# A change to a kernel

A Trainium2 kernel in Tile. Each change is traced through the code before it is run; then its result is given, and at the end why.

## The inputs

From the reference program:

~~~python
D_MODEL = 1024
BATCH = 1
SEQ = 512
DEPTH = 2
EPS = 1e-6
DA_HEADS = 8
DA_QK_DIM = 64
DA_V_DIM = 2 * DA_QK_DIM
DA_WIDTH = DA_HEADS * DA_V_DIM
Q_BLOCK = 128
ML_HEADS = 4
ML_QK_DIM = 128
ML_V_DIM = 256
ML_WIDTH = ML_HEADS * ML_V_DIM
ML_CHUNK = 128
CONV_WIDTH = 4
SG_GROUPS = 8
SG_CHUNK = 128
SG_WIDTH = 2 * D_MODEL
SG_GROUP_DIM = SG_WIDTH // SG_GROUPS
EVEN_SIZES = (
    DA_HEADS * 2 * DA_QK_DIM,
    DA_HEADS * 2 * DA_QK_DIM,
    DA_WIDTH,
    DA_WIDTH,
    2 * ML_HEADS * ML_QK_DIM,
    ML_WIDTH,
    ML_HEADS,
    ML_HEADS,
    ML_WIDTH,
    ML_WIDTH,
)
EVEN_IN = sum(EVEN_SIZES)
ODD_SIZES = (SG_WIDTH, SG_WIDTH, SG_WIDTH)
ODD_IN = sum(ODD_SIZES)
DEPTH_2 = 1
N_META = 16
CONV_WIDTH_2 = 3
D_CONV = D_MODEL
CONV_GROUPS = 16
SB_HEAD_DIM = 64
SB_HEADS = 16
D_ATTN = SB_HEADS * SB_HEAD_DIM
N_BRANCH = 2
D_IN = 3 * D_CONV + 3 * D_ATTN + N_BRANCH * D_MODEL
D_FF = 2816
RMS_EPS = 1e-6
_drawn_inputs = setup_inputs
def setup_inputs(seed=0):
    out = dict(first_inputs(seed))
    for name, value in second_inputs(seed + 1).items():
        if name != "x":
            out[name + "_2"] = value
    return out
def setup_inputs(seed=0):
    import zlib
    import numpy as np
    out = dict(_drawn_inputs(seed))
    spreads = {}
    factors = {'l0_b_igate': 64.0,
     'l0_conv_b': 3.16,
     'l0_lambda_q2': 5.565,
     'l0_lambda_k2': 27.493,
     'b_gate_2': 8.0,
     'l0_lambda_q1': 64.0,
     'l0_lambda_k1': 64.0}
    for name, (base, spread) in spreads.items():
        noise = np.random.default_rng([zlib.crc32(name.encode()), seed]).standard_normal(out[name].shape)
        drawn = base * np.exp(spread * noise) if base else spread * noise
        out[name] = __import__('jax').numpy.asarray(drawn.astype(out[name].dtype))
    for name, factor in factors.items():
        out[name] = (out[name] * factor).astype(out[name].dtype)
    return out
~~~

## The kernel

This version passes the check below. Parts that the changes do not touch are left out, as marked.

~~~python
from contextlib import ExitStack
import concourse.bass as bass
import concourse.tile as tile
from concourse import mybir
from concourse._compat import with_exitstack
F32 = mybir.dt.float32
F32R = mybir.dt.float32r
BF16 = mybir.dt.bfloat16
AF = mybir.ActivationFunctionType
ALU = mybir.AluOpType
AX = mybir.AxisListType
PSUM = bass.MemoryType.PSUM
EPS = 1e-6
MARK = lambda n: None
NEG = -1.0e30
SET_LN_EXP = 6
SET_GELU = 11
SET_SIGMOID = 2
NBANK = {"mm": 3, "at": 5}
D = 1024
S = 512
KT = 8
META = 16
L2 = 528
Q0 = 12
NQ = 516
HQ = 258
FF = 2816
@with_exitstack
def kernel_body(ctx: ExitStack, tc: tile.TileContext, a, out):
    nc = tc.nc
    V, A, G, T = nc.vector, nc.scalar, nc.gpsimd, nc.tensor
    pp = ctx.enter_context(tc.tile_pool(name="pp", bufs=1, space=PSUM))
    dr = ctx.enter_context(tc.tile_pool(name="dr", bufs=1, space=bass.MemoryType.DRAM))
    const = ctx.enter_context(tc.tile_pool(name="const", bufs=1))
    xsp = ctx.enter_context(tc.tile_pool(name="xsp", bufs=18))
    wrp = ctx.enter_context(tc.tile_pool(name="wrp", bufs=3))
    wsp = ctx.enter_context(tc.tile_pool(name="wsp", bufs=3))
    nrm = ctx.enter_context(tc.tile_pool(name="nrm", bufs=1))
    def load_set(set_id):
        ins = mybir.InstLoadActFuncSet(
            name=nc.get_next_instruction_name(), act_func_set_id=set_id,
            engine=mybir.EngineType.Activation, ins=[], outs=[])
        tc.keep_in_program_order(A.add_instruction(ins))
    def pst(tag, n=512, name="ps"):
        return pp.tile([128, n], F32, tag=tag, name=name, bufs=NBANK[tag])
    def split(src, hi, lo):
        A.copy(hi, src)
        V.tensor_tensor(lo, src, hi.bitcast(F32), op=ALU.subtract)
    def split_scaled(src, sc, hi, lo):
        A.activation(hi, src, AF.Copy, scale=sc)
        V.scalar_tensor_tensor(lo, src, sc, hi.bitcast(F32), op0=ALU.mult, op1=ALU.subtract)
    def load_w(w, k0, nk, c0, ncol):
        raw = wrp.tile([128, nk, ncol], F32, tag="wraw", name="wraw")
        nc.sync.dma_start(raw, w[k0 * 128:(k0 + nk) * 128, c0:c0 + ncol].rearrange("(k p) c -> p k c", p=128))
        return raw
    def split_w(raw, pool=None, tag=""):
        pool = pool or wsp
        sh = list(raw.shape)
        hi = pool.tile(sh, F32R, tag="whi" + tag, name="whi")
        lo = pool.tile(sh, F32R, tag="wlo" + tag, name="wlo")
        split(raw, hi, lo)
        return hi, lo
    def mm3(ps, ah, al, bh, bl, first, last, **kw):
        T.matmul(ps, lhsT=ah, rhs=bh, start=first, stop=False, **kw)
        T.matmul(ps, lhsT=ah, rhs=bl, start=False, stop=False, **kw)
        T.matmul(ps, lhsT=al, rhs=bh, start=False, stop=last, **kw)
    def w_cols(w, c0, n):
        for c in range(c0, c0 + n, 128):
            yield split_w(load_w(w, 0, KT, c, 128))
    def proj(wt, xs, c0, n):
        ps = pst("mm", n)
        wh, wl = wt
        for k in range(KT):
            mm3(ps, wh[:, k, :], wl[:, k, :], xs[k][0][:, c0:c0 + n], xs[k][1][:, c0:c0 + n], k == 0, k == KT - 1)
        return ps
    def ctile(shape, dt=F32, name="c"):
        return const.tile(shape, dt, tag=name, name=name)
    MARK('init')
    load_set(SET_LN_EXP)
    ones = ctile([128, 128], name="ones")
    G.memset(ones, 1.0)
    ident = ctile([128, 128], name="ident")
    G.affine_select(ident, ones, pattern=[[1, 128]], compare_op=ALU.is_equal, fill=0.0, base=0, channel_multiplier=-1)
    identb = ctile([128, 128], BF16, name="identb")
    A.copy(identb, ident)
    epsc = ctile([128, 1], name="epsc")
    G.memset(epsc, EPS)
    onesr = ctile([128, 128], F32R, name="onesr")
    A.copy(onesr, ones)
    def mask(name, n, base, cm, step, op, fill):
        m = ctile([128, n], BF16, name=name)
        with tc.tile_pool(name="scr_" + name, bufs=1) as scr:
            f = scr.tile([128, n], F32, name="f")
            G.memset(f, 0.0)
            G.affine_select(f, f, pattern=[[step, n]], compare_op=op, fill=fill, base=base, channel_multiplier=cm)
            A.copy(m, f)
        return m
    m_qs = mask("m_qs", 128, 0, 1, -1, ALU.is_ge, NEG)
    m_sq = mask("m_sq", 128, 0, 1, -1, ALU.is_gt, NEG)
    m_mt = mask("m_mt", META, Q0, 1, -1, ALU.is_gt, NEG)
# ... lines 102 to 109 left out
    def pv(name, i):
        c = col0[name] + i
        return pcol[:, c:c + 1]
    hd = dr.tile([KT, 128, L2], F32, name="hd")
    h = [None] * KT
    def new_h(pool):
        for i in range(KT):
            h[i] = pool.tile([128, L2], F32, tag=f"h{i}", name=f"h{i}")
    def load_h(pool, c0, n):
        new_h(pool)
        for i in range(KT):
            G.dma_start(h[i][:, c0:c0 + n], hd[i][:, c0:c0 + n])
    def save_h(i, c0, n):
        G.dma_start(hd[i][:, c0:c0 + n], h[i][:, c0:c0 + n])
    def new_xs():
        return (xsp.tile([128, L2], F32R, tag="xs", name="xh"), xsp.tile([128, L2], F32R, tag="xs", name="xl"))
    def make_xs(i, gname, c0, n, st):
        xh, xl = new_xs()
        hs = h[i][:, c0:c0 + n]
        split_scaled(hs, pv(gname, i), xh[:, :n], xl[:, :n])
        if i == 0:
            st["acc"] = nrm.tile([128, L2], F32, tag="acc", name="acc")
            G.tensor_tensor(st["acc"][:, :n], hs, hs, op=ALU.mult)
        else:
            sq = nrm.tile([128, L2], F32, tag="sq", name="sq", bufs=2)
            A.activation(sq[:, :n], hs, AF.Square)
            G.tensor_tensor(st["acc"][:, :n], st["acc"][:, :n], sq[:, :n], op=ALU.add)
        return xh, xl
    def rsqrt_rows(ps, dst, width):
        A.activation(dst, ps, AF.Ln, scale=1.0 / width, bias=epsc[:, 0:1])
        A.activation(dst, dst, AF.Exp, scale=-0.5)
    def stats_bc(acc, n, width):
        r = nrm.tile([128, L2], F32, tag="rbc", name="rbc")
        step = n if n <= 512 else n // 2
        for o in range(0, n, step):
            ps = pst("at", step, "ps_st")
            T.matmul(ps, lhsT=ones, rhs=acc[:, o:o + step], start=True, stop=True)
            rsqrt_rows(ps, r[:, o:o + step], width)
        return r
    def stats_tok(acc, width):
        ps = pst("at", 4, "ps_rt")
        for t in range(4):
            T.matmul(ps[:, t:t + 1], lhsT=acc[:, t * 128:(t + 1) * 128], rhs=ones[:, 0:1], start=True, stop=True)
        r = nrm.tile([128, 4], F32, tag="rtok", name="rtok")
        rsqrt_rows(ps, r, width)
        return r
    def sigmoid_exp(d, pool, tag, bufs, n):
        s = pool.tile([128, n], F32, tag=tag, name="sg", bufs=bufs)
        V.tensor_scalar(s, d, -80.0, None, op0=ALU.max)
        A.activation(s, s, AF.Exp, scale=-1.0)
        A.activation(s, s, AF.Ln, bias=1.0)
        A.activation(s, s, AF.Exp, scale=-1.0)
        return s
    def post_norm(yo, acc, c0, n, gname, nxt):
        r = stats_bc(acc, n, D)
        for i in range(KT):
            V.scalar_tensor_tensor(yo[i][:, :n], yo[i][:, :n], pv(gname, i), r[:, :n], op0=ALU.mult, op1=ALU.mult)
            V.tensor_tensor(h[i][:, c0:c0 + n], h[i][:, c0:c0 + n], yo[i][:, :n], op=ALU.add)
            nxt(i)
    def evac_y(ps_list, i, st, yt=None):
        if yt is None:
            yt = xsp.tile([128, L2], F32, tag="xs", name="yo")
        o = 0
        if i == 0:
            st["acc"] = nrm.tile([128, L2], F32, tag="acc", name="acc2")
        for ps in ps_list:
            m = ps.shape[-1]
            A.copy(yt[:, o:o + m], ps)
            if i == 0:
                A.activation(st["acc"][:, o:o + m], ps, AF.Square)
            else:
                sq = nrm.tile([128, L2], F32, tag="sq", name="sq", bufs=2)
                A.activation(sq[:, :m], ps, AF.Square)
                V.tensor_tensor(st["acc"][:, o:o + m], st["acc"][:, o:o + m], sq[:, :m], op=ALU.add)
            o += m
        return yt
    def out_proj(w, nk, y, st):
        yo = []
        for tags in (("at",) * 4, ("mm", "mm", "mm", "at")):
# ... lines 189 to 202 left out
    st = {}
    with tc.tile_pool(name="start", bufs=1) as sp:
        xt = []
        for t in range(4):
            x_t = sp.tile([128, D], F32, tag=f"xt{t}", name=f"xt{t}")
            nc.sync.dma_start(x_t, a["x"][0, t * 128:(t + 1) * 128, :])
            xt.append(x_t)
        prow = [sp.tile([128, 128], F32, tag=f"prow{i}", name=f"prow{i}") for i in range(2)]
# ... lines 211 to 233 left out
        xs = []
# ... lines 235 to 241 left out
        mt = sp.tile([META, D], F32, tag="meta", name="mt")
        A.dma_start(mt, a["meta_tokens_2"])
        psm = pp.tile([128, KT, META], F32, tag="at", name="ps_m", bufs=5)
# ... lines 245 to 249 left out
        lam4 = sp.tile([1, 4, 64], F32, tag="lam4", name="lam4")
        for i, nm in enumerate(("l0_lambda_q1", "l0_lambda_q2", "l0_lambda_k1", "l0_lambda_k2")):
            A.dma_start(lam4[:, i, :], a[nm].rearrange("(o c) -> o c", o=1))
        lam2 = sp.tile([1, 2, 64], F32, tag="lam2", name="lam2")
        V.tensor_tensor(lam2, lam4[:, 0:2, :], lam4[:, 2:4, :], op=ALU.mult)
        lamr = sp.tile([1, 4], F32, tag="lamr", name="lamr")
# ... lines 256 to 259 left out
        ps = pst("at", 4, "ps_lam")
# ... lines 261 to 271 left out
        rt = stats_tok(st["acc"], D)
    def tok_proj(w, c0, xs):
        halves = [split_w(load_w(w, k, 4, c0, 256)) for k in (0, 4)]
        for t in range(4):
            ps = pst("mm", 256, "ps_v")
            for k in range(KT):
                wh, wl = halves[k // 4]
                c = slice(t * 128, (t + 1) * 128)
                mm3(ps, xs[k][0][:, c], xs[k][1][:, c], wh[:, k % 4, :], wl[:, k % 4, :], k == 0, k == KT - 1)
            yield t, ps
    w = a["l0_w_in"]
    with ExitStack() as l0:
        yp = l0.enter_context(tc.tile_pool(name="y0", bufs=1))
        y = [yp.tile([128, S], F32, tag=f"y{i}", name=f"y{i}") for i in range(16)]
        with tc.tile_pool(name="l0", bufs=1) as lp:
            def lt(tag, bufs=1, n=S, dt=F32, p=128, name=None):
                return lp.tile([p, n] if isinstance(n, int) else [p] + list(n), dt, tag=tag, name=name or tag, bufs=bufs)
            def v_proj(c0):
                vh = lt("vh", 2, (4, 256), F32R)
                vl = lt("vl", 2, (4, 256), F32R)
                for t, ps in tok_proj(w, c0, xs):
                    split_scaled(ps, rt[:, t:t + 1], vh[:, t, :], vl[:, t, :])
                return vh, vl
            def silu_gate(ps):
                z = lt("t", 2)
                V.tensor_tensor(z, ps, rb, op=ALU.mult)
                sg = sigmoid_exp(z, lp, "sg", 3, S)
                G.tensor_tensor(sg, sg, z, op=ALU.mult)
                return sg
# ... lines 301 to 352 left out
            V.tensor_copy(acol, ps)
            def row_bc(src, hd_, masked=False):
                ps = pst("at", S, "ps_bc")
                T.matmul(ps, lhsT=sel[:, hd_, :], rhs=src, start=True, stop=not masked)
                if masked:
                    T.matmul(ps, lhsT=identb, rhs=m_st.rearrange("p a b -> p (a b)"), start=False, stop=True)
                return ps
            def qk_proj(c0, ti, nm):
                ps = proj(next(w_cols(w, c0, 128)), xs, 0, S)
                t_ = lt("t", 2)
# ... lines 363 to 519 left out
        with tc.tile_pool(name="h1", bufs=1) as hp:
# ... lines 521 to 525 left out
            def nxt(i):
                xs.append(make_xs(i, "l1_pre_g", META, S, st2))
                save_h(i, META, S)
# ... lines 529 to 532 left out
    rt = stats_tok(st2["acc"], D)
    load_set(SET_GELU)
    with ExitStack() as l1:
        yp = l1.enter_context(tc.tile_pool(name="y1", bufs=1))
        y = [yp.tile([128, S], F32, tag=f"y{i}", name=f"y{i}") for i in range(16)]
        with tc.tile_pool(name="l1", bufs=1) as lp:
            def lt(tag, bufs=1, n=S, dt=F32, p=128, name=None):
                return lp.tile([p, n] if isinstance(n, int) else [p] + list(n), dt, tag=tag, name=name or tag, bufs=bufs)
# ... lines 541 to 562 left out
            for g in range(8):
# ... lines 564 to 591 left out
                for m in range(2):
# ... lines 593 to 595 left out
                    A.activation(th, z, AF.Tanh, scale=0.5)
                    V.scalar_tensor_tensor(th, th, 1.0, z, op0=ALU.add, op1=ALU.mult)
                    V.scalar_tensor_tensor(y[2 * g + m], th, 0.5, vs[m], op0=ALU.mult, op1=ALU.mult)
        MARK('L1out')
        with tc.tile_pool(name="h2", bufs=1) as hp:
            load_h(hp, 0, L2)
            st = {}
            yo = out_proj(a["l1_w_out"], 16, y, st)
            load_set(SET_LN_EXP)
            st2 = {}
            xs = []
            def nxt(i):
                xs.append(make_xs(i, "g_pre_mix_2", 0, L2, st2))
                save_h(i, 0, L2)
            post_norm(yo, st["acc"], META, S, "l1_post_g", nxt)
    w = a["w_in_2"][0]
    with ExitStack() as b2:
        my = b2.enter_context(tc.tile_pool(name="my", bufs=1))
        rb = stats_bc(st2["acc"], L2, D)
        load_set(SET_SIGMOID)
        def proj2(wt, xs, c0, hn):
            return [proj(wt, xs, c0, hn), proj(wt, xs, c0 + hn, hn)]
        def evac_r(pss, c0, hn, dst):
            for i, ps in enumerate(pss):
                V.tensor_tensor(dst[:, i * hn:(i + 1) * hn], ps, rb[:, c0 + i * hn:c0 + (i + 1) * hn], op=ALU.mult)
        def yot():
            return [my.tile([128, NQ], F32R, tag="yo", name="yo", bufs=16) for _ in range(2)]
        part = [my.tile([128, NQ], F32, tag=f"part{i}", name=f"part{i}") for i in range(KT)]
        mx = tc.alloc_tile_pool(name="mx", bufs=1)
        def mt_(tag, bufs=1, n=NQ, dt=F32, p=128):
            return mx.tile([p, n] if isinstance(n, int) else [p] + list(n), dt, tag=tag, name=tag, bufs=bufs)
        MARK('MXconv')
        yc = []
        bw, cw, hw = (w_cols(w, o, D) for o in (0, 1024, 2048))
        for m in range(KT):
            cc = mt_("t1", 2, L2)[:, :NQ]
            evac_r(proj2(next(cw), xs, Q0, HQ), Q0, HQ, cc)
            hc = mt_("t2", 2)
            evac_r(proj2(next(hw), xs, Q0, HQ), Q0, HQ, hc)
            G.tensor_tensor(cc, cc, hc, op=ALU.mult)
            V.tensor_scalar(hc, cc, pv("conv_w_mix_2", 16 + m), None, op0=ALU.mult)
            for tp in (1, 2):
                V.scalar_tensor_tensor(hc[:, tp:], cc[:, :NQ - tp], pv("conv_w_mix_2", (2 - tp) * 8 + m), hc[:, tp:],
                                       op0=ALU.mult, op1=ALU.add)
            bt = mt_("t3", 1, L2)[:, :NQ]
            evac_r(proj2(next(bw), xs, Q0, HQ), Q0, HQ, bt)
            V.tensor_tensor(bt, bt, hc, op=ALU.mult)
            yh, yl = yot()
            split(bt, yh, yl)
            yc.append((yh, yl))
        def gated(gate_c0, bi, wp, src, emit):
            gw = w_cols(w, gate_c0, D)
            pw = w_cols(wp, 0, D)
            for m in range(KT):
                gt = mt_("t1", 2, L2)[:, :NQ]
                evac_r(proj2(next(gw), xs, Q0, HQ), Q0, HQ, gt)
                A.activation(gt, gt, AF.Sigmoid, bias=pv("b_gate_2", bi * 8 + m))
                emit(m, proj2(next(pw), src, 0, HQ), gt)
        def emit_conv(m, pss, sg):
            for i, ps in enumerate(pss):
                V.tensor_tensor(part[m][:, i * HQ:(i + 1) * HQ], ps, sg[:, i * HQ:(i + 1) * HQ], op=ALU.mult)
        MARK('MXpc')
        gated(6144, 0, a["w_proj_conv_2"][0], yc, emit_conv)
        MARK('MXatt')
        vbuf = []
        for i in range(2):
            t4 = [mt_(f"v{i}{p}", 1, (4, 256), F32R) for p in "hl"]
            t1 = [mt_(f"vm{i}{p}", 1, 256, F32R, META) for p in "hl"]
            for x_ in t4 + t1:
                G.memset(x_.bitcast(F32), 0.0)
            vbuf.append((t4, t1))
        ot = []
        kw, vw, qw = (w_cols(w, o, D) for o in (4096, 5120, 3072))
        for m in range(KT):
            kt = mt_("t1", 2, L2)
            evac_r(proj2(next(kw), xs, 0, 264), 0, 264, kt)
            kh, kl = mt_("kh", 2, L2, F32R), mt_("kl", 2, L2, F32R)
            split(kt, kh, kl)
            qt = mt_("t2", 2)
            evac_r(proj2(next(qw), xs, Q0, HQ), Q0, HQ, qt)
            qh, ql = mt_("qh", 2, NQ, F32R), mt_("ql", 2, NQ, F32R)
            split_scaled(qt, 0.125, qh, ql)
            vt = mt_("t3", 1, L2)
            evac_r(proj2(next(vw), xs, 0, 264), 0, 264, vt)
            (vh, vl), (vmh, vml) = vbuf[m % 2]
            ps = pst("at", S, "ps_vt").rearrange("p (a b) -> p a b", a=4)
            for b in range(4):
                T.transpose(ps[:, b, :], vt[:, META + b * 128:META + (b + 1) * 128], ident)
            pm = pst("at", 128, "ps_vm")
            T.transpose(pm[:META, :], vt[:, :META], ident)
            for hh in range(2):
                sc = slice(hh * 64, hh * 64 + 64)
                dc = slice(hh * 192, hh * 192 + 64)
                split(ps[:, :, sc], vh[:, :, dc], vl[:, :, dc])
                split(pm[:META, sc], vmh[:, dc], vml[:, dc])
            po = pst("at", S, "ps_o")
            first = True
            amts = []
            for hh in range(2):
                pr = slice(64 * hh, 64 * hh + 64)
                vc = slice(hh * 128, hh * 128 + 128)
                pa = pst("at", S, "ps_am")
                for qb in range(4):
                    n = 128 * (qb + 1)
                    nk = META + n
                    qs = slice(4 + 128 * qb, 4 + n)
                    ps = pst("at", S, "ps_z")
                    fc = mt_("fc", 3, 530)
                    bt = mt_("bt", 3, L2)
                    if nk <= S:
                        parts = [(ps, 0, nk)]
                    else:
                        parts = [(pst("at", META, "ps_zm"), 0, META), (ps, META, n)]
                    for p_, k0, kn in parts:
                        has_diag = k0 + kn == nk
                        mm3(p_[:, :kn], qh[pr, qs], ql[pr, qs], kh[pr, k0:k0 + kn], kl[pr, k0:k0 + kn], True, not has_diag)
                        if has_diag:
                            T.matmul(p_[:, kn - 128:kn], lhsT=identb, rhs=m_sq, start=False, stop=True)
                        A.activation(fc[:, k0:k0 + kn], p_[:, :kn], AF.Sigmoid, scale=-1.0)
                        A.activation(bt[:, k0:k0 + kn], p_[:, :kn], AF.Sigmoid)
                    G.memset(fc[:, nk:nk + 1], 1.0)
                    V.tensor_tensor_scan(out=fc[:, nk - 1::-1], data0=fc[:, nk - 1::-1], data1=fc[:, nk - 1::-1],
                                         initial=1.0, op0=ALU.mult, op1=ALU.bypass)
                    V.tensor_tensor(bt[:, :nk], bt[:, :nk], fc[:, 1:nk + 1], op=ALU.mult)
                    pt = pst("at", S, "ps_aT")
                    for s in range(qb + 1):
                        T.transpose(pt[:, s * 128:(s + 1) * 128], bt[:, META + s * 128:META + (s + 1) * 128], ident)
                    T.transpose(pa[:META, qb * 128:n], bt[:, :META], ident)
                    ah, al = mt_("ah", 2, S, F32R), mt_("al", 2, S, F32R)
                    split(pt[:, :n], ah[:, :n], al[:, :n])
                    for s in range(qb + 1):
                        ss = slice(s * 128, (s + 1) * 128)
                        mm3(po[:, qb * 128:n], vh[:, s, vc], vl[:, s, vc], ah[:, ss], al[:, ss], first, False,
                            skip_group_check=True)
                        first = False
                amh, aml = mt_("amh", 1, S, F32R, META), mt_("aml", 1, S, F32R, META)
                split(pa[:META, :], amh, aml)
                mm3(po, vmh[:, vc], vml[:, vc], amh, aml, False, hh == 1, skip_group_check=True)
            fm, bm = mt_("fm", 1, (2, META + 1)), mt_("bm", 1, (2, META))
            G.memset(fm[:, :, META:META + 1], 1.0)
            for hh in range(2):
                pr = slice(64 * hh, 64 * hh + 64)
                zm = pst("at", META, "ps_zq")
                mm3(zm, qh[pr, 0:128], ql[pr, 0:128], kh[pr, :META], kl[pr, :META], True, False)
                T.matmul(zm, lhsT=identb, rhs=m_mt, start=False, stop=True)
                A.activation(fm[:, hh, :META], zm, AF.Sigmoid, scale=-1.0)
                A.activation(bm[:, hh, :], zm, AF.Sigmoid)
            for hh in range(2):
                V.tensor_tensor_scan(out=fm[:, hh, META - 1::-1], data0=fm[:, hh, META - 1::-1],
                                     data1=fm[:, hh, META - 1::-1], initial=1.0, op0=ALU.mult, op1=ALU.bypass)
            V.tensor_tensor(bm, bm, fm[:, :, 1:], op=ALU.mult)
            pa = pst("at", 8, "ps_aq")
            for hh in range(2):
                T.transpose(pa[:META, hh * 4:hh * 4 + 4], bm[0:4, hh, :], ident[0:4, 0:4])
            aqh, aql = mt_("aqh", 1, 8, F32R, META), mt_("aql", 1, 8, F32R, META)
            split(pa[:META, :], aqh, aql)
            pq = pst("at", 4, "ps_oq")
            for hh in range(2):
                vc = slice(hh * 128, hh * 128 + 128)
                mm3(pq, vmh[:, vc], vml[:, vc], aqh[:, hh * 4:hh * 4 + 4], aql[:, hh * 4:hh * 4 + 4], hh == 0, hh == 1)
            oh, ol = yot()
            split(pq, oh[:, :4], ol[:, :4])
            split(po, oh[:, 4:], ol[:, 4:])
            ot.append((oh, ol))
        def emit_attn(m, pss, sg):
            for i, ps in enumerate(pss):
                s_ = slice(i * HQ, (i + 1) * HQ)
                V.tensor_tensor(sg[:, s_], ps, sg[:, s_], op=ALU.mult)
            G.tensor_tensor(part[m], part[m], sg, op=ALU.add)
        MARK('MXpa')
        gated(7168, 1, a["w_proj_attn_2"][0], ot, emit_attn)
        MARK('MXout')
        mg = []
        for m in range(KT):
            xh, xl = new_xs()
            split(part[m], xh[:, :NQ], xl[:, :NQ])
            mg.append((xh, xl))
        st = {}
        yo = []
        load_set(SET_LN_EXP)
        mx.release()
        mx_h = b2.enter_context(tc.tile_pool(name="h3", bufs=1))
        load_h(mx_h, Q0, NQ)
        ow = w_cols(a["w_out_2"][0], 0, D)
        for m in range(KT):
            yo.append(evac_y(proj2(next(ow), mg, 0, HQ), m, st, part[m]))
        st2 = {}
        xs = []
        def nxt(i):
            xs.append(make_xs(i, "g_pre_ffn_2", Q0, NQ, st2))
            save_h(i, Q0, NQ)
        post_norm(yo, st["acc"], Q0, NQ, "g_post_mix_2", nxt)
        rb = stats_bc(st2["acc"], NQ, D)
    MARK('FFup')
    load_set(SET_GELU)
    with ExitStack() as ff:
        fp = ff.enter_context(tc.tile_pool(name="fp", bufs=2))
        act = [fp.tile([128, S], F32, tag=f"act{i}", name=f"act{i}", bufs=1) for i in range(22)]
        gpb = fp.tile([128, D], F32, tag="gpb", name="gpb", bufs=1)
        wu = a["w_up_gate_2"][0]
        uw, gw = w_cols(wu, 0, FF), w_cols(wu, FF, FF)
        for m in range(22):
            wt = next(uw)
            u = fp.tile([128, NQ], F32, tag="u", name="u")
            for i in range(2):
                ps = proj(wt, xs, i * HQ, HQ)
                V.tensor_tensor(u[:, i * HQ:(i + 1) * HQ], ps, rb[:, i * HQ:(i + 1) * HQ], op=ALU.mult)
            cv = fp.tile([128, S], F32, tag="cv", name="cv")
# ... lines 804 to 811 left out
        ht = [fp.tile([128, D], F32, tag=f"ht{t}", name=f"ht{t}", bufs=1) for t in range(4)]
        for i in range(KT):
            hl = fp.tile([128, S], F32, tag="hl", name="hl")
# ... lines 815 to 820 left out
        for i in range(2):
            grow = nrm.tile([128, L2], F32, tag="sq", name="grow", bufs=2)
# ... lines 823 to 830 left out
        pss = [[pst(next(tags), S, "ps_d") for _ in range(2)] for _ in range(4)]
        def down(k, t, ah, al, wh, wl):
            for i in range(2):
                cs = slice(i * 512, (i + 1) * 512)
                mm3(pss[t][i], ah[:, t * 128:(t + 1) * 128], al[:, t * 128:(t + 1) * 128], wh[:, cs], wl[:, cs],
                    k == 0, k == 21)
# ... lines 837 to 847 left out
        for t in range(4):
            for k, *ops in held:
                down(k, t, *ops)
            sq = nrm.tile([128, L2], F32, tag="sq", name="sq", bufs=2)[:, :S]
            ss = fp.tile([128, 3], F32, tag="ss", name="ss")
# ... lines 853 to 856 left out
            for i in range(2):
                cs = slice(i * 512, (i + 1) * 512)
                o_ = fp.tile([128, S], F32, tag="u", name="o_")
# ... lines 860 to 862 left out
_INS = [
# ... lines 864 to 869 left out
def kernel(**inputs):
# ... lines 871 to 875 left out
    for name in _INS:
        arr = _np.ascontiguousarray(inputs[name])
        arrays[f"in_{name}_dram"] = arr
        aps[name] = nc.dram_tensor(f"in_{name}_dram", arr.shape, mybir.dt.from_np(arr.dtype), kind="ExternalInput").ap()
    out = nc.dram_tensor("out_0_dram", (1, S, D), F32, kind="ExternalOutput").ap()
# ... lines 881 to 885 left out
~~~

## The check

Each version is built for the chip and then run in the instruction-level simulator with its race detector on. The run must end, and the outputs must be finite and agree with the reference within bounds. A version can fail by a data race, a semaphore race, a deadlock, NaN or inf, wrong values, a read of memory that it has not written, or a refusal by the build. The simulator fills memory that was never written with NaN and refuses most reads of bytes that still belong to an earlier tile. Tile gives a tile its slot at its first write; tiles of one tag take their slots in the order in which the code first writes them, while other ready work may be reordered; a deadlock over slots is found when the kernel is built.

## Change 1, to the kernel above

~~~diff
--- before.py
+++ after.py
@@ -97,8 +97,6 @@
             A.copy(m, f)
         return m
     m_qs = mask("m_qs", 128, 0, 1, -1, ALU.is_ge, NEG)
-    m_sq = mask("m_sq", 128, 0, 1, -1, ALU.is_gt, NEG)
-    m_mt = mask("m_mt", META, Q0, 1, -1, ALU.is_gt, NEG)
     vecs = [
         ("l0_pre_g", 8), ("l0_conv_w", 32), ("l0_conv_b", 8), ("l0_da_head_g", 1), ("l0_ml_head_g", 2),
         ("l0_post_g", 8), ("l1_pre_g", 8), ("l1_sg_norm_g", 16), ("l1_post_g", 8), ("g_pre_mix_2", 8),
@@ -612,158 +610,268 @@
     with ExitStack() as b2:
         my = b2.enter_context(tc.tile_pool(name="my", bufs=1))
         rb = stats_bc(st2["acc"], L2, D)
-        load_set(SET_SIGMOID)
         def proj2(wt, xs, c0, hn):
             return [proj(wt, xs, c0, hn), proj(wt, xs, c0 + hn, hn)]
         def evac_r(pss, c0, hn, dst):
             for i, ps in enumerate(pss):
                 V.tensor_tensor(dst[:, i * hn:(i + 1) * hn], ps, rb[:, c0 + i * hn:c0 + (i + 1) * hn], op=ALU.mult)
-        def yot():
-            return [my.tile([128, NQ], F32R, tag="yo", name="yo", bufs=16) for _ in range(2)]
-        part = [my.tile([128, NQ], F32, tag=f"part{i}", name=f"part{i}") for i in range(KT)]
+        def tt(tag, bufs):
+            return my.tile([128, L2], F32, tag=tag, name=tag, bufs=bufs)
+        MARK('MXatt')
+        of = [my.tile([128, NQ], F32, tag=f"of{i}", name=f"of{i}") for i in range(KT)]
+        mx = tc.alloc_tile_pool(name="mxa", bufs=1)
+        def mt_(tag, bufs=1, n=S, dt=F32, p=128):
+            return mx.tile([p, n] if isinstance(n, int) else [p] + list(n), dt, tag=tag, name=tag, bufs=bufs)
+        MR = 48
+        xsm = [mt_("xm" + p, 1, (KT, MR), F32R) for p in "hl"]
+        accm = mt_("accm", 1, MR)
+        for x_ in xsm:
+            G.memset(x_.bitcast(F32), 0.0)
+        G.memset(accm, 1.0)
+        for r in (0, 32):
+            G.tensor_copy(accm[:, r:r + META], st2["acc"][:, :META])
+            for i in range(KT):
+                for x_, y_ in zip(xsm, xs[i]):
+                    G.tensor_copy(x_[:, i, r:r + META], y_[:, :META].bitcast(F32))
+        rt = stats_tok(st2["acc"][:, META:], D)
+        ps = pst("at", 1, "ps_rm")
+        T.matmul(ps[:MR, :], lhsT=accm, rhs=ones[:, 0:1], start=True, stop=True)
+        rtm = mt_("rtm", 1, 1)
+        rsqrt_rows(ps[:MR, :], rtm[:MR, :], D)
+        tri = mt_("tri", 1, 128, F32R)
+        triq = mt_("triq", 1, MR, F32R, MR)
+        nones = mt_("nones", 1, 128, F32R)
+        sums = [mt_(f"sums{hh}", 1, MR, F32R) for hh in range(2)]
+        m_st = mt_("m_st", 1, 128, BF16)
+        m_qm = mt_("m_qm", 1, (KT, 4), BF16, MR)
+        f = mt_("e", 5)
+        G.memset(f[:, :256], -1.0)
+        A.copy(nones, f[:, :128])
+        G.affine_select(f[:, 128:256], f[:, :128], pattern=[[-1, 128]], compare_op=ALU.is_ge, fill=0.0, base=0,
+                        channel_multiplier=1)
+        A.copy(tri, f[:, 128:256])
+        G.memset(triq.bitcast(F32), 0.0)
+        for r in (0, 32):
+            A.copy(triq[r:r + META, r:r + META], f[0:META, 128:128 + META])
+        for hh, x_ in enumerate(sums):
+            G.memset(x_.bitcast(F32), 0.0)
+            A.copy(x_[:, 32 * hh:32 * hh + META], f[:, :META])
+        G.memset(f[:, 256:512], 0.0)
+        G.affine_select(f[:, 256:384], f[:, 256:384], pattern=[[1, 128]], compare_op=ALU.is_gt, fill=NEG, base=0,
+                        channel_multiplier=-1)
+        A.copy(m_st, f[:, 256:384])
+        fq = f[:, 384:416].rearrange("p (a b) -> p a b", a=KT)
+        G.affine_select(fq, fq, pattern=[[0, KT], [1, 4]], compare_op=ALU.is_gt, fill=NEG, base=Q0,
+                        channel_multiplier=-1)
+        for r in (0, 32):
+            A.copy(m_qm[r:r + META], fq[:META])
+        A.copy(m_qm[16:32], fq[32:48])
+        vbuf = [[mt_(f"v{i}{p}", 1, (4, 256), F32R) for p in "hl"] for i in range(3)]
+        vm = [mt_(f"vm{p}", 1, 1024, F32R, MR) for p in "hl"]
+        km = [mt_(f"km{p}", 1, (KT, MR), F32R) for p in "hl"]
+        q4 = [mt_(f"q4{p}", 1, (KT, 4), F32R) for p in "hl"]
+        for x_ in [x_ for v_ in vbuf for x_ in v_] + vm + km:
+            G.memset(x_.bitcast(F32), 0.0)
+        def values(g):
+            ws = [split_w(load_w(w, k, 4, 5120 + 256 * g, 256)) for k in (0, 4)]
+            for t in range(5):
+                ps = pst("mm", 256, "ps_v")
+                mr = 128 if t < 4 else MR
+                for k in range(KT):
+                    wh, wl = ws[k // 4]
+                    if t < 4:
+                        c = slice(META + t * 128, META + (t + 1) * 128)
+                        xh, xl = (x_[:, c] for x_ in xs[k])
+                    else:
+                        xh, xl = (x_[:, k, :] for x_ in xsm)
+                    mm3(ps[:mr], xh, xl, wh[:, k % 4, :], wl[:, k % 4, :], k == 0, k == KT - 1)
+                if t < 4:
+                    for j in range(2):
+                        vh, vl = (x_[:, t, :].rearrange("p (b d) -> p b d", b=2)[:, :, :64]
+                                  for x_ in vbuf[(2 * g + j) % 3])
+                        split_scaled(ps[:, 128 * j:128 * j + 128].rearrange("p (b d) -> p b d", b=2),
+                                     rt[:, t:t + 1], vh, vl)
+                else:
+                    for hh in range(2):
+                        r = slice(32 * hh, 32 * hh + META)
+                        vh, vl = (x_[r, 256 * g:256 * (g + 1)].rearrange("p (a b d) -> p a b d", a=2, b=2)[:, :, hh, :]
+                                  for x_ in vm)
+                        split_scaled(ps[r, :].rearrange("p (a b d) -> p a b d", a=2, b=2)[:, :, hh, :],
+                                     rtm[r, :], vh, vl)
+        kw = dict(skip_group_check=True)
+        def soft(ps, p=128, n=S):
+            V.tensor_scalar(ps, ps, 80.0, None, op0=ALU.min)
+            e = mt_("e", 5)[:p, :n]
+            A.activation(e, ps, AF.Exp)
+            A.activation(e, e, AF.Ln, bias=1.0)
+            eh, el = mt_("eh", 4, S, F32R)[:p, :n], mt_("el", 4, S, F32R)[:p, :n]
+            V.tensor_copy(eh, e)
+            V.tensor_tensor(el, e, eh.bitcast(F32), op=ALU.subtract)
+            return e, eh, el
+        def weights(ps, p=128, n=S):
+            a_ = mt_("e", 5)[:p, :n]
+            A.activation(a_, ps, AF.Exp)
+            ah, al = mt_("ah", 2, S, F32R)[:p, :n], mt_("al", 2, S, F32R)[:p, :n]
+            split(a_, ah, al)
+            return ah, al
+        def minus(ps, m_, sp, c0, n):
+            for x_ in sp:
+                T.matmul(ps, lhsT=m_, rhs=x_[:, c0:c0 + n], start=False, stop=False, **kw)
+        kw_, qw_ = (w_cols(w, o, D) for o in (4096, 3072))
+        for m in range(KT):
+            kt = tt("t1", 2)
+            evac_r(proj2(next(kw_), xs, 0, 264), 0, 264, kt)
+            kh, kl = mt_("kh", 2, L2, F32R), mt_("kl", 2, L2, F32R)
+            split(kt, kh, kl)
+            qt = tt("t2", 2)[:, :NQ]
+            evac_r(proj2(next(qw_), xs, Q0, HQ), Q0, HQ, qt)
+            qh, ql = mt_("qh", 2, NQ, F32R), mt_("ql", 2, NQ, F32R)
+            split_scaled(qt, 0.125, qh, ql)
+            if m % 2 == 0:
+                values(m // 2)
+            vh, vl = vbuf[m % 3]
+            for x_, y_ in zip(km, (kh, kl)):
+                for hh in range(2):
+                    r = slice(64 * hh, 64 * hh + 64)
+                    G.tensor_copy(x_[r, m, 32 * hh:32 * hh + META], y_[r, :META].bitcast(F32))
+            for x_, y_ in zip(q4, (qh, ql)):
+                G.tensor_copy(x_[:, m, :], y_[:, :4].bitcast(F32))
+            def scores(ps, hh, b, start):
+                pr = slice(64 * hh, 64 * hh + 64)
+                ks = slice(META + 128 * b, META + 128 * b + 128)
+                qs = slice(4 + 128 * b, NQ)
+                mm3(ps, kh[pr, ks], kl[pr, ks], qh[pr, qs], ql[pr, qs], start, False, **kw)
+                T.matmul(ps[:, :128], lhsT=identb, rhs=m_st, start=False, stop=True, **kw)
+            pb, pa = [], []
+            for hh in range(2):
+                ps = pst("at", S, "ps_z13")
+                scores(ps[:, 384:], hh, 3, True)
+                scores(ps[:, :384], hh, 1, False)
+                pb.append(ps)
+                if hh == 0:
+                    pc = pst("at", S, "ps_z2")
+                    scores(pc[:, :256], 0, 2, True)
+                    sb = [soft(ps)]
+            scores(pc[:, 256:], 1, 2, False)
+            sc = soft(pc)
+            sb.append(soft(pb[1]))
+            for hh in range(2):
+                ps = pst("at", S, "ps_z0")
+                scores(ps, hh, 0, True)
+                pa.append(ps)
+            pm = pst("at", S, "ps_zm")
+            mm3(pm[:MR], km[0][:, m, :], km[1][:, m, :], qh[:, 4:], ql[:, 4:], True, True, **kw)
+            po = None
+            def pv_(n0, a_, c0, hh, b):
+                vs = slice(64 * hh, 64 * hh + 128)
+                for l_, r_, first in ((vh, 0, po_first[0]), (vh, 1, False), (vl, 0, False)):
+                    T.matmul(po[:, n0:], lhsT=l_[:, b, vs], rhs=a_[r_][:, c0:c0 + S - n0], start=first, stop=False, **kw)
+                po_first[0] = False
+            po_first = [True]
+            g0 = []
+            for hh in range(2):
+                e, eh, el = sb[hh]
+                ps = pb[hh]
+                minus(ps[:, 384:], tri, (eh, el), 384, 128)
+                minus(ps[:, :384], tri, (eh, el), 0, 384)
+                minus(ps[:, 128:384], nones, sc[1:], 256 * hh, 256)
+                minus(ps[:, 256:384], nones, (eh, el), 384, 128)
+                minus(pc[:, 256 * hh:256 * hh + 256], tri, sc[1:], 256 * hh, 256)
+                minus(pc[:, 256 * hh + 128:256 * hh + 256], nones, (eh, el), 384, 128)
+                G.tensor_tensor(e[:, 128:384], e[:, 128:384], sc[0][:, 256 * hh:256 * hh + 256], op=ALU.add)
+                G.tensor_tensor(e[:, 256:384], e[:, 256:384], e[:, 384:], op=ALU.add)
+                gh, gl = mt_("gh", 1, S, F32R), mt_("gl", 1, S, F32R)
+                V.tensor_copy(gh[:, :384], e[:, :384])
+                V.tensor_tensor(gl[:, :384], e[:, :384], gh[:, :384].bitcast(F32), op=ALU.subtract)
+                e0, e0h, e0l = soft(pa[hh])
+                minus(pa[hh], tri, (e0h, e0l), 0, S)
+                minus(pa[hh][:, 128:], nones, (gh, gl), 0, 384)
+                G.tensor_tensor(e0[:, 128:], e0[:, 128:], e[:, :384], op=ALU.add)
+                gh, gl = mt_("gh", 1, S, F32R), mt_("gl", 1, S, F32R)
+                V.tensor_copy(gh, e0)
+                V.tensor_tensor(gl, e0, gh.bitcast(F32), op=ALU.subtract)
+                minus(pm[:MR], sums[hh], (gh, gl), 0, S)
+                ab = weights(ps)
+                if po is None:
+                    po = pst("at", S, "ps_o")
+                pv_(384, ab, 384, hh, 3)
+                pv_(128, ab, 0, hh, 1)
+                aa = weights(pa[hh])
+                pv_(0, aa, 0, hh, 0)
+            _, emh, eml = soft(pm[:MR], MR)
+            minus(pm[:MR], triq, (emh, eml), 0, S)
+            ac = weights(pc)
+            for hh in range(2):
+                pv_(256, ac, 256 * hh, hh, 2)
+            am = weights(pm[:MR], MR)
+            ms = slice(128 * m, 128 * m + 128)
+            mm3(po, vm[0][:, ms], vm[1][:, ms], *am, False, True, **kw)
+            A.copy(of[m][:, 4:], po)
+        pm = pst("at", 32, "ps_zq")
+        for m in range(KT):
+            c = slice(4 * m, 4 * m + 4)
+            mm3(pm[:MR, c], km[0][:, m, :], km[1][:, m, :], q4[0][:, m, :], q4[1][:, m, :], m == 0, False, **kw)
+        T.matmul(pm[:MR], lhsT=identb[:MR, :MR], rhs=m_qm.rearrange("p a b -> p (a b)"), start=False, stop=True, **kw)
+        _, emh, eml = soft(pm[:MR], MR, 32)
+        minus(pm[:MR], triq, (emh, eml), 0, 32)
+        ah, al = weights(pm[:MR], MR, 32)
+        po = pst("at", 32, "ps_oq")
+        for m in range(KT):
+            c = slice(4 * m, 4 * m + 4)
+            ms = slice(128 * m, 128 * m + 128)
+            mm3(po[:, c], vm[0][:, ms], vm[1][:, ms], ah[:, c], al[:, c], True, True)
+        for m in range(KT):
+            A.copy(of[m][:, :4], po[:, 4 * m:4 * m + 4])
+        mx.release()
         mx = tc.alloc_tile_pool(name="mx", bufs=1)
-        def mt_(tag, bufs=1, n=NQ, dt=F32, p=128):
-            return mx.tile([p, n] if isinstance(n, int) else [p] + list(n), dt, tag=tag, name=tag, bufs=bufs)
+        def yot(tag):
+            return [mx.tile([128, NQ], F32R, tag=tag, name=tag, bufs=16) for _ in range(2)]
+        part = [mx.tile([128, NQ], F32, tag=f"part{i}", name=f"part{i}") for i in range(KT)]
         MARK('MXconv')
         yc = []
         bw, cw, hw = (w_cols(w, o, D) for o in (0, 1024, 2048))
         for m in range(KT):
-            cc = mt_("t1", 2, L2)[:, :NQ]
+            cc = tt("t1", 2)[:, :NQ]
             evac_r(proj2(next(cw), xs, Q0, HQ), Q0, HQ, cc)
-            hc = mt_("t2", 2)
+            hc = tt("t2", 2)[:, :NQ]
             evac_r(proj2(next(hw), xs, Q0, HQ), Q0, HQ, hc)
             G.tensor_tensor(cc, cc, hc, op=ALU.mult)
             V.tensor_scalar(hc, cc, pv("conv_w_mix_2", 16 + m), None, op0=ALU.mult)
             for tp in (1, 2):
                 V.scalar_tensor_tensor(hc[:, tp:], cc[:, :NQ - tp], pv("conv_w_mix_2", (2 - tp) * 8 + m), hc[:, tp:],
                                        op0=ALU.mult, op1=ALU.add)
-            bt = mt_("t3", 1, L2)[:, :NQ]
+            bt = tt("t3", 1)[:, :NQ]
             evac_r(proj2(next(bw), xs, Q0, HQ), Q0, HQ, bt)
             V.tensor_tensor(bt, bt, hc, op=ALU.mult)
-            yh, yl = yot()
+            yh, yl = yot("yc")
             split(bt, yh, yl)
             yc.append((yh, yl))
+        ot = []
+        for m in range(KT):
+            oh, ol = yot("yo")
+            split(of[m], oh, ol)
+            ot.append((oh, ol))
         def gated(gate_c0, bi, wp, src, emit):
             gw = w_cols(w, gate_c0, D)
             pw = w_cols(wp, 0, D)
             for m in range(KT):
-                gt = mt_("t1", 2, L2)[:, :NQ]
+                gt = tt("t1", 2)[:, :NQ]
                 evac_r(proj2(next(gw), xs, Q0, HQ), Q0, HQ, gt)
                 A.activation(gt, gt, AF.Sigmoid, bias=pv("b_gate_2", bi * 8 + m))
                 emit(m, proj2(next(pw), src, 0, HQ), gt)
-        def emit_conv(m, pss, sg):
+        def emit_attn(m, pss, sg):
             for i, ps in enumerate(pss):
                 V.tensor_tensor(part[m][:, i * HQ:(i + 1) * HQ], ps, sg[:, i * HQ:(i + 1) * HQ], op=ALU.mult)
-        MARK('MXpc')
-        gated(6144, 0, a["w_proj_conv_2"][0], yc, emit_conv)
-        MARK('MXatt')
-        vbuf = []
-        for i in range(2):
-            t4 = [mt_(f"v{i}{p}", 1, (4, 256), F32R) for p in "hl"]
-            t1 = [mt_(f"vm{i}{p}", 1, 256, F32R, META) for p in "hl"]
-            for x_ in t4 + t1:
-                G.memset(x_.bitcast(F32), 0.0)
-            vbuf.append((t4, t1))
-        ot = []
-        kw, vw, qw = (w_cols(w, o, D) for o in (4096, 5120, 3072))
-        for m in range(KT):
-            kt = mt_("t1", 2, L2)
-            evac_r(proj2(next(kw), xs, 0, 264), 0, 264, kt)
-            kh, kl = mt_("kh", 2, L2, F32R), mt_("kl", 2, L2, F32R)
-            split(kt, kh, kl)
-            qt = mt_("t2", 2)
-            evac_r(proj2(next(qw), xs, Q0, HQ), Q0, HQ, qt)
-            qh, ql = mt_("qh", 2, NQ, F32R), mt_("ql", 2, NQ, F32R)
-            split_scaled(qt, 0.125, qh, ql)
-            vt = mt_("t3", 1, L2)
-            evac_r(proj2(next(vw), xs, 0, 264), 0, 264, vt)
-            (vh, vl), (vmh, vml) = vbuf[m % 2]
-            ps = pst("at", S, "ps_vt").rearrange("p (a b) -> p a b", a=4)
-            for b in range(4):
-                T.transpose(ps[:, b, :], vt[:, META + b * 128:META + (b + 1) * 128], ident)
-            pm = pst("at", 128, "ps_vm")
-            T.transpose(pm[:META, :], vt[:, :META], ident)
-            for hh in range(2):
-                sc = slice(hh * 64, hh * 64 + 64)
-                dc = slice(hh * 192, hh * 192 + 64)
-                split(ps[:, :, sc], vh[:, :, dc], vl[:, :, dc])
-                split(pm[:META, sc], vmh[:, dc], vml[:, dc])
-            po = pst("at", S, "ps_o")
-            first = True
-            amts = []
-            for hh in range(2):
-                pr = slice(64 * hh, 64 * hh + 64)
-                vc = slice(hh * 128, hh * 128 + 128)
-                pa = pst("at", S, "ps_am")
-                for qb in range(4):
-                    n = 128 * (qb + 1)
-                    nk = META + n
-                    qs = slice(4 + 128 * qb, 4 + n)
-                    ps = pst("at", S, "ps_z")
-                    fc = mt_("fc", 3, 530)
-                    bt = mt_("bt", 3, L2)
-                    if nk <= S:
-                        parts = [(ps, 0, nk)]
-                    else:
-                        parts = [(pst("at", META, "ps_zm"), 0, META), (ps, META, n)]
-                    for p_, k0, kn in parts:
-                        has_diag = k0 + kn == nk
-                        mm3(p_[:, :kn], qh[pr, qs], ql[pr, qs], kh[pr, k0:k0 + kn], kl[pr, k0:k0 + kn], True, not has_diag)
-                        if has_diag:
-                            T.matmul(p_[:, kn - 128:kn], lhsT=identb, rhs=m_sq, start=False, stop=True)
-                        A.activation(fc[:, k0:k0 + kn], p_[:, :kn], AF.Sigmoid, scale=-1.0)
-                        A.activation(bt[:, k0:k0 + kn], p_[:, :kn], AF.Sigmoid)
-                    G.memset(fc[:, nk:nk + 1], 1.0)
-                    V.tensor_tensor_scan(out=fc[:, nk - 1::-1], data0=fc[:, nk - 1::-1], data1=fc[:, nk - 1::-1],
-                                         initial=1.0, op0=ALU.mult, op1=ALU.bypass)
-                    V.tensor_tensor(bt[:, :nk], bt[:, :nk], fc[:, 1:nk + 1], op=ALU.mult)
-                    pt = pst("at", S, "ps_aT")
-                    for s in range(qb + 1):
-                        T.transpose(pt[:, s * 128:(s + 1) * 128], bt[:, META + s * 128:META + (s + 1) * 128], ident)
-                    T.transpose(pa[:META, qb * 128:n], bt[:, :META], ident)
-                    ah, al = mt_("ah", 2, S, F32R), mt_("al", 2, S, F32R)
-                    split(pt[:, :n], ah[:, :n], al[:, :n])
-                    for s in range(qb + 1):
-                        ss = slice(s * 128, (s + 1) * 128)
-                        mm3(po[:, qb * 128:n], vh[:, s, vc], vl[:, s, vc], ah[:, ss], al[:, ss], first, False,
-                            skip_group_check=True)
-                        first = False
-                amh, aml = mt_("amh", 1, S, F32R, META), mt_("aml", 1, S, F32R, META)
-                split(pa[:META, :], amh, aml)
-                mm3(po, vmh[:, vc], vml[:, vc], amh, aml, False, hh == 1, skip_group_check=True)
-            fm, bm = mt_("fm", 1, (2, META + 1)), mt_("bm", 1, (2, META))
-            G.memset(fm[:, :, META:META + 1], 1.0)
-            for hh in range(2):
-                pr = slice(64 * hh, 64 * hh + 64)
-                zm = pst("at", META, "ps_zq")
-                mm3(zm, qh[pr, 0:128], ql[pr, 0:128], kh[pr, :META], kl[pr, :META], True, False)
-                T.matmul(zm, lhsT=identb, rhs=m_mt, start=False, stop=True)
-                A.activation(fm[:, hh, :META], zm, AF.Sigmoid, scale=-1.0)
-                A.activation(bm[:, hh, :], zm, AF.Sigmoid)
-            for hh in range(2):
-                V.tensor_tensor_scan(out=fm[:, hh, META - 1::-1], data0=fm[:, hh, META - 1::-1],
-                                     data1=fm[:, hh, META - 1::-1], initial=1.0, op0=ALU.mult, op1=ALU.bypass)
-            V.tensor_tensor(bm, bm, fm[:, :, 1:], op=ALU.mult)
-            pa = pst("at", 8, "ps_aq")
-            for hh in range(2):
-                T.transpose(pa[:META, hh * 4:hh * 4 + 4], bm[0:4, hh, :], ident[0:4, 0:4])
-            aqh, aql = mt_("aqh", 1, 8, F32R, META), mt_("aql", 1, 8, F32R, META)
-            split(pa[:META, :], aqh, aql)
-            pq = pst("at", 4, "ps_oq")
-            for hh in range(2):
-                vc = slice(hh * 128, hh * 128 + 128)
-                mm3(pq, vmh[:, vc], vml[:, vc], aqh[:, hh * 4:hh * 4 + 4], aql[:, hh * 4:hh * 4 + 4], hh == 0, hh == 1)
-            oh, ol = yot()
-            split(pq, oh[:, :4], ol[:, :4])
-            split(po, oh[:, 4:], ol[:, 4:])
-            ot.append((oh, ol))
-        def emit_attn(m, pss, sg):
+        def emit_conv(m, pss, sg):
             for i, ps in enumerate(pss):
                 s_ = slice(i * HQ, (i + 1) * HQ)
                 V.tensor_tensor(sg[:, s_], ps, sg[:, s_], op=ALU.mult)
             G.tensor_tensor(part[m], part[m], sg, op=ALU.add)
+        load_set(SET_SIGMOID)
         MARK('MXpa')
         gated(7168, 1, a["w_proj_attn_2"][0], ot, emit_attn)
+        MARK('MXpc')
+        gated(6144, 0, a["w_proj_conv_2"][0], yc, emit_conv)
         MARK('MXout')
         mg = []
         for m in range(KT):
~~~

### Trace

1. The diff, hunk by hunk.
- Hunk 1 removes the const tiles `m_sq` and `m_mt`.
- Hunk 2, opening: drops `load_set(SET_SIGMOID)`, `yot` and `part`; adds `tt` tags and `of0..7` in pool `my`, and pool `mxa`.
- Constants: `xsm`, `accm`, `rt`, `rtm`, `tri`, `triq`, `nones`, `sums`, `m_st`, `m_qm`, scratch `f` of tag "e", `vbuf` (3), `vm`, `km`, `q4`.
- `values(g)`: V projection through PSUM tag "mm".
- Per-`m` loop: PSUM tag "at" tiles `pb`, `pc`, `pa`, `pm`, `po`; SBUF tags e(5), eh/el(4), ah/al(2), gh/gl(1).
- Meta-query tail: `ps_zq`, `ps_oq`.
- New pool `mx` with `yc`(16), `yo`(16) and `part`; the gates are swapped and the sigmoid load moves down.

2. Removed names and table sets. The printed uses of `m_sq` and `m_mt` all lie in the deleted attention block; lines 102 to 109, 301 to 352 and 363 to 519 are left out. `load_set(SET_LN_EXP)` before `post_norm` stays active through the new Exp and Ln calls, and `load_set(SET_SIGMOID)` precedes both `gated` calls. The deleted block carried no explicit waits; Tile derives them.

3. Are the constants written before they are read? `xsm`, `triq`, `sums`, `vbuf`, `vm` and `km` get a `G.memset`. `accm` is set to 1.0 and `rtm[:MR]` is written by `rsqrt_rows`. `f[:, :256]` and `f[:, 256:512]` are set in full. `m_qm` rows 0-15 and 32-47 come from the loop, rows 16-31 from `A.copy(m_qm[16:32], fq[32:48])`. `q4[:, m, :]` is written on each trip, before the tail. `of[m][:, 4:]` and `of[m][:, :4]` together cover 516 columns. Every byte has a writer.

4. Are the start partitions legal? `A.copy(m_qm[16:32], fq[32:48])` is a ScalarE write starting at partition 16. The other partition-offset accesses start at 0, 32 or 64. The Trainium skill gives the 0/32/64/96 rule for matmul tiles ("TensorE: Matmul & The Clock Gate"); for a ScalarE output it does not say. This stays open as a possible refusal at the point where the instruction is traced.

5. `vbuf` and the head layout. `values(0)` at m=0 fills `vbuf[0]`, `vbuf[1]`; `values(1)` at m=2 fills 2 and 0; `values(2)` at m=4 fills 1 and 2; `values(3)` at m=6 fills 0 and 1. Trip m reads `vbuf[m % 3]`: m=3 reads 0, m=5 reads 2, m=7 reads 1, each the pair just written. Head 0 sits in columns 0-63 and head 1 in 128-191. `vs` for hh=0 is 0:128 (values, zeros); for hh=1 it is 64:192 (zeros, values). The heads land on output partitions 0-63 and 64-127, as intended.

6. Do two accumulation groups clash in a bank? `scores(ps[:, 384:], hh, 3, True)` clears the bank's bits. The next call on columns 0-383 with start False then overwrites, which is the idiom the Trainium skill gives in "PSUM — Partial Sum Buffer". `pc` uses start True on columns 0-255 and False on 256-511. `po` starts on 384-511; block 1 adds on 384-511 and overwrites 128-383; block 0 overwrites 0-127. The VectorE `min` in `soft` leaves the bits set, so `minus` adds onto the clamped scores. The sums are sound.

7. How many "at" banks does one trip hold? `NBANK["at"]` is 5. The order of first writes at m=0 is:
- `pb[0]`: slot 1
- `pc`: slot 2
- `pb[1]`: slot 3
- `pa[0]`: slot 4
- `pa[1]`: slot 5
- `pm`: a sixth tile
- `po`: a seventh tile

`ps_rt` and `ps_rm` were released earlier by `rsqrt_rows`. `pm` must therefore wait for a release. The last readers are: `pb[0]` at `weights(ps)` (hh=0), `pa[0]` at `weights(pa[0])`, `pb[1]` and `pa[1]` at their hh=1 `weights`, and `pc` at `ac = weights(pc)`.

8. Can `pb[0]` release without `pm`? Its Exp needs the four `minus` calls on `ps`, which need only `sb[0]` and `sc`, and it needs an "e" slot. Tag "e" in order: `f` (released), `sb[0]`, `sc`, `sb[1]`, `e0` of `pa[0]`, then `a_` of `ab`. That makes five live tiles, so `a_` gets the last slot. Ready work may be reordered, so `pb[0]` releases and `pm` takes slot 1. No cycle yet.

9. Can `po` get a slot? The banks are now `pm`, `pc`, `pb[1]`, `pa[0]`, `pa[1]`. `pa[0]` releases at the Exp of `aa`, which needs an "e" slot and `minus(pa[0][:, 128:], nones, (gh, gl), ...)`. The first `gh` needs only the GpSimd adds on `e`. The `e` of `sb[0]` frees after the add into `e0`, and `ab`'s `a_` frees after its split. `aa`'s Exp can run, `pa[0]` releases, and `po` takes slot 4. `ab` and `aa` hold the two ah/al slots until `pv_`, which now runs. The second `gh` waits for the `minus` on `pa[0]`, then feeds `minus(pm...)`, which has its bank. For eh/el(4): `sb[0]`, `sc`, `sb[1]` and `e0h` fill it; `sb[0]`'s frees after the `minus` on `pc`, so hh=1 proceeds. With reordering allowed, seven tiles fit five banks, so the suspicion from step 7 does not end in a forced cycle. It depends on `weights(ps)` moving ahead of the `pm` matmuls.

10. Later trips. At m=1 `pb[0]` is written after `po` of m=0 in tag order, and everything of m=0 finishes without m=1's tiles. m=7 repeats this pattern; the tail has fewer tiles.

11. Does SBUF fit during attention? Per partition:
- `xsp`: 18×2112 = 38016
- `wrp` and `wsp`: 9×4096 = 36864
- `nrm`: about 8500
- `my`: `of` 8×2064 = 16512, `tt` 5×2112 = 10560
- `mxa`: xsm 3072, e 10240, vbuf 24576, vm 8192, km 3072, eh/el 16384, ah/al 8192, kh/kl 8448, qh/ql 8256, gh/gl 4096, small tiles about 2500; about 97000

The total is about 207500 plus `const`, against about 212992 usable. The size of `const` is partly left out; its printed tiles `ones`, `ident`, `identb`, `onesr` and `m_qs` add about 2100. The margin is about 3 KiB, less the unseen tiles.

12. Does SBUF fit after `mx.release()`? The new `mx` holds 40×2064 = 82560, or 83200 with 32-byte padding. With the 110452 outside it the total is about 193700, which fits. After its release, `evac_y(..., part[m])` writes `part[m]`, and `post_norm` reads and writes it. `part` now belongs to `mx`, where before it belonged to `my`. `mx.release()` is printed before `load_h(mx_h, ...)` and before `yo.append(evac_y(..., part[m]))`. The tiles are used after their pool is released, while pool `h3` may take those bytes.

13. Weighing. The use of `part` after `mx.release()` is certain on every schedule. It is most likely refused when the kernel is built. The ScalarE write at partition 16 and the tight SBUF total in step 11 are possible refusals that would come earlier and fall in the same class. The seven-on-five PSUM pattern is a possible deadlock, found only at scheduling. The forecast is a refusal by the build.

Verdict before the run: the build refuses it (chance of passing: 3 in 100).

### Result

The version was refused by the build.

~~~text
AssertionError: activation bias partition size mismatch: AP[0] has 128 partitions, AP[1] has 48 partitions
  line 990, in kernel: kernel_body(tc, aps, out)
  line 640, in kernel_body: rsqrt_rows(ps[:MR, :], rtm[:MR, :], D)
  line 137, in rsqrt_rows: A.activation(dst, ps, AF.Ln, scale=1.0 / width, bias=epsc[:, 0:1])
~~~

## Trying a fix

The message sets a bias of 128 partitions (AP[0]) against an activation operand of 48 (AP[1]). Change 1 adds `rsqrt_rows(ps[:MR, :], rtm[:MR, :], D)` with `MR = 48`, the first printed call on fewer than 128 rows, while `rsqrt_rows` passes all of `epsc[:, 0:1]`. No step of the trace found this. The bias must cover the rows of `ps`; cutting it inside the helper serves every caller. No other printed activation pairs a 128-row bias tile with fewer rows. The build stopped at line 640, so two later slips named in the trace are still hidden and are mended too. Step 4: the copy at partition 16 gives way to copies starting at 0 and 32. Step 12: `part` gets a pool that outlives `mx`.

~~~diff
--- before.py
+++ after.py
@@ -135,5 +135,5 @@
         return xh, xl
     def rsqrt_rows(ps, dst, width):
-        A.activation(dst, ps, AF.Ln, scale=1.0 / width, bias=epsc[:, 0:1])
+        A.activation(dst, ps, AF.Ln, scale=1.0 / width, bias=epsc[:ps.shape[0], 0:1])
         A.activation(dst, dst, AF.Exp, scale=-0.5)
     def stats_bc(acc, n, width):
@@ -664,7 +664,6 @@
         G.affine_select(fq, fq, pattern=[[0, KT], [1, 4]], compare_op=ALU.is_gt, fill=NEG, base=Q0,
                         channel_multiplier=-1)
-        for r in (0, 32):
-            A.copy(m_qm[r:r + META], fq[:META])
-        A.copy(m_qm[16:32], fq[32:48])
+        A.copy(m_qm, fq[:MR])
+        A.copy(m_qm[32:48], fq[:META])
         vbuf = [[mt_(f"v{i}{p}", 1, (4, 256), F32R) for p in "hl"] for i in range(3)]
         vm = [mt_(f"vm{p}", 1, 1024, F32R, MR) for p in "hl"]
@@ -824,8 +823,9 @@
             A.copy(of[m][:, :4], po[:, 4 * m:4 * m + 4])
         mx.release()
+        mp = b2.enter_context(tc.tile_pool(name="mp", bufs=1))
         mx = tc.alloc_tile_pool(name="mx", bufs=1)
         def yot(tag):
             return [mx.tile([128, NQ], F32R, tag=tag, name=tag, bufs=16) for _ in range(2)]
-        part = [mx.tile([128, NQ], F32, tag=f"part{i}", name=f"part{i}") for i in range(KT)]
+        part = [mp.tile([128, NQ], F32, tag=f"part{i}", name=f"part{i}") for i in range(KT)]
         MARK('MXconv')
         yc = []
~~~

The bias now has 48 rows for the short call and 128 elsewhere. Rows 16 to 31 of `m_qm` keep `NEG`, since `Q0 - p + c` is at most -1 there. Pool `mp` opens after `mxa` is released and closes with `b2`, so the attention peak is unchanged and `part` outlives `mx`. What remains is the SBUF margin of about 3 KiB, which rests on left-out tiles, and seven PSUM tiles passing through five slots. A pass is more likely than not. Chance of passing: 66 in 100.

The patched version failed with a data race.

~~~text
PsumBankConflict: PSUM bank conflict (core 0): PE WRITE(ps_z2_9860) and the earlier PE WRITE(ps_z2_9860) both use PSUM bank 1, partitions 0-31, and nothing orders them: the earlier instruction is PE instruction #5797 and engine PE is only synchronized with PE instructions through #5712. PSUM collision: two Tensor Engine matmuls from different row tiles (stationary operands at SBUF partitions 0 and 64, tiling mode 64x128) write the same PSUM bank quadrant (partitions 0-127 and 0-127) without ordering. The PE array runs different row tiles of one tiling mode concurrently; on trn2 this is NRT error 1004 (PSUM_COLLISION) at 4 or more fp32 columns per matmul and silently wrong sums at 1-2 columns. Order the two with a semaphore wait, or put them on different banks. (neuron-cc's scheduler fences such pairs, in a pass concourse does not run; Tile serializes the accesses to each PSUM bank.)
[cut]
~~~

### A second try, on top of the first

The first fault is gone and the build completes; a fault it hid now shows, a collision in `ps_z2`. For the tile `pc`, change 1 calls `scores(pc[:, :256], 0, 2, True)` and `scores(pc[:, 256:], 1, 2, False)`. Their `mm3` operands lie at partitions 0 to 63 and 64 to 127, the row tiles 0 and 64 of mode 64x128. Disjoint columns do not help, as both write one bank in quadrants 0-127, and Tile gives two TensorE accesses queue order only. Step 6 checked only accumulation bits. `pb` and `pa` hold one head per bank. A further bank would strain the five slots. A repair can take one head off its row tile: zero rows under head 1's keys make its contraction 128 rows, as `km` does. Slot `t3` is idle during attention.

~~~diff
--- before.py
+++ after.py
@@ -717,4 +717,6 @@
             for x_ in sp:
                 T.matmul(ps, lhsT=m_, rhs=x_[:, c0:c0 + n], start=False, stop=False, **kw)
+        kz = my.tile([128, L2], F32R, tag="t3", name="kz", bufs=1)
+        G.memset(kz.bitcast(F32), 0.0)
         kw_, qw_ = (w_cols(w, o, D) for o in (4096, 3072))
         for m in range(KT):
@@ -752,5 +754,8 @@
                     scores(pc[:, :256], 0, 2, True)
                     sb = [soft(ps)]
-            scores(pc[:, 256:], 1, 2, False)
+            for i, y_ in enumerate((kh, kl)):
+                G.tensor_copy(kz[64:128, 128 * i:128 * i + 128], y_[64:128, META + 256:META + 384].bitcast(F32))
+            mm3(pc[:, 256:], kz[:, :128], kz[:, 128:256], qh[:, 260:], ql[:, 260:], False, False, **kw)
+            T.matmul(pc[:, 256:384], lhsT=identb, rhs=m_st, start=False, stop=True, **kw)
             sc = soft(pc)
             sb.append(soft(pb[1]))
~~~

Bank `pc` then sees row tile 0 and full-height matmuls, but never row tile 64. The mix of a 64-row and a full tile already occurs with `identb` in the passing kernel. The zero rows add nothing to head 1's scores. `kz` takes the `t3` slot, whose size stays 2112 bytes, and frees it before the convolution writes there; the PSUM order stays the same. Wrong values or a later fault hidden by this collision remain possible. Chance of passing: 77 in 100.

The patched version passed the check.

The pass confirms that head 1's padded keys cure the `ps_z2` collision, and that attention fits SBUF and the slots of tag "at"; the patched version was not run on a chip. It gives up row tile 64 for that one block, with two more GpSimd copies per trip. The first try calls two hidden slips; no run tested the `m_qm` copies or pool `mp` alone, so neither is proven a fault. No other printed bank mixes the two heads' row tiles.

## Why change 1 failed

The rule for the refusal comes from the message: a bias given as an access pattern must cover as many partitions as the operand it is paired with. The builder asserts this as it traces the instruction. Before the change, the printed callers `stats_bc` and `stats_tok` passed whole `pst` tiles, as tall as `epsc`.

The second fault has its own rule. As the Trainium skill says in "PSUM — Partial Sum Buffer", TensorE writes from different row tiles of one tiling mode into one bank and quadrant collide, whichever columns they write, so software has to order them or separate them. Tile gives two TensorE accesses queue order only. Before the change, each head's scores had their own `ps_z`, `ps_zm` or `ps_zq` tile, and two live tiles never share a bank.

On a chip. The build refuses this version, so no program exists and nothing reaches a chip.

The trace in hindsight. The forecast of a refusal was right, for a wrong cause. Step 13 rested mainly on step 12, `part[m]` used after `mx.release()`, which the build never reached. Step 3 quoted `rtm[:MR]` and `rsqrt_rows` but checked only who writes the tile. Step 6 looked for accumulation groups that clash in `pc` and stopped at columns and bits, without asking which array rows each head uses. What it found about the bits holds, but its closing "The sums are sound" is false for `pc`, where the two heads' matmuls collide.

The passing run settles step 9 and the fit of step 11 for the patched version: it keeps the seven "at" tiles on five banks and the attention pools at the same size, and it was built. It does not settle steps 4 and 12, because the first try replaced the copy at partition 16 and moved `part` before either line was reached.

To carry over. When a change calls an existing helper on a partition slice such as `ps[:MR]`, open the helper and compare the partition count of every per-partition operand it supplies itself, such as a bias, with that of the slice. When it packs the outputs of several matmuls, here those of two heads, into one PSUM bank, also compare the start partitions of their operands, not only the columns.
